# A change to a kernel

A Trainium2 kernel in Tile. Each change is traced through the code before it is run; then its result is given, and at the end why.

## The inputs

From the reference program:

~~~python
D_MODEL = 2048
BATCH = 1
SEQ = 256
DEPTH = 1
N_MEM = 256
MIX_W = D_MODEL // 2
GLA_HEADS = 4
GLA_DV = MIX_W // GLA_HEADS
GLA_DK = GLA_DV // 2
GLA_RANK = 16
GLA_TAU = 16.0
GLA_CHUNK = 64
SB_HEADS = 8
SB_DH = MIX_W // SB_HEADS
SB_BLOCK = 128
MEM_HEADS = 4
MEM_DH = MIX_W // MEM_HEADS
N_BRANCH = 3
D_FF = int(math.ceil(8 * D_MODEL / 3 / 256) * 256)
EPS = 1e-6
SPLIT_SIZES = [
    GLA_HEADS * GLA_DK,
    GLA_HEADS * GLA_DK,
    GLA_HEADS * GLA_DV,
    GLA_HEADS * GLA_DV,
    GLA_RANK,
    SB_HEADS * SB_DH,
    SB_HEADS * SB_DH,
    SB_HEADS * SB_DH,
    MEM_HEADS * MEM_DH,
    N_BRANCH * D_MODEL,
]
IN_W = int(sum(SPLIT_SIZES))
SPLIT_POINTS = [int(p) for p in np.cumsum(SPLIT_SIZES)[:-1]]
kernel_name = "hybrid_gla_stickbreaking_memxattn_gated"
_drawn_inputs = setup_inputs
def setup_inputs(seed: int = 0) -> dict:
    key = jax.random.key(seed)
    ks = jax.random.split(key, 24)
    L, D = DEPTH, D_MODEL
    def w(k, shape, fan_in):
        return jax.random.normal(k, shape, jnp.float32) * (fan_in ** -0.5)
    def gain(k, shape):
        return 1.0 + 0.02 * jax.random.normal(k, shape, jnp.float32)
    return {
        "x": jax.random.normal(ks[0], (BATCH, SEQ, D), jnp.float32),
        "mem": jax.random.normal(ks[1], (BATCH, N_MEM, D), jnp.float32),
        "attn_norm": gain(ks[2], (L, D)),
        "w_in": w(ks[3], (L, D, IN_W), D),
        "gla_w_a2": w(ks[4], (L, GLA_RANK, GLA_HEADS * GLA_DK), GLA_RANK),
        "gla_b_a": 0.1 * jax.random.normal(ks[5], (L, GLA_HEADS * GLA_DK), jnp.float32),
        "gla_out_norm": gain(ks[6], (L, GLA_DV)),
        "w_br_gla": w(ks[7], (L, GLA_HEADS * GLA_DV, D), GLA_HEADS * GLA_DV),
        "sb_q_norm": gain(ks[8], (L, SB_DH)),
        "sb_k_norm": gain(ks[9], (L, SB_DH)),
        "w_br_sb": w(ks[10], (L, SB_HEADS * SB_DH, D), SB_HEADS * SB_DH),
        "mem_norm": gain(ks[11], (L, D)),
        "w_mem_kv": w(ks[12], (L, D, 2 * MEM_HEADS * MEM_DH), D),
        "mem_q_norm": gain(ks[13], (L, MEM_DH)),
        "mem_k_norm": gain(ks[14], (L, MEM_DH)),
        "w_br_mem": w(ks[15], (L, MEM_HEADS * MEM_DH, D), MEM_HEADS * MEM_DH),
        "w_o": w(ks[16], (L, D, D), D),
        "ffn_norm": gain(ks[17], (L, D)),
        "w_gate_up": w(ks[18], (L, D, 2 * D_FF), D),
        "w_down": w(ks[19], (L, D_FF, D), D_FF),
    }
def setup_inputs(seed=0):
    import zlib
    import numpy as np
    out = dict(_drawn_inputs(seed))
    spreads = {}
    factors = {'attn_norm': 3.408,
     'gla_b_a': 4.056,
     'gla_out_norm': 8.0,
     'sb_q_norm': 29.378,
     'sb_k_norm': 25.3,
     'mem_norm': 8.0,
     'mem_q_norm': 8.0,
     'mem_k_norm': 8.0,
     'ffn_norm': 12.112}
    for name, (base, spread) in spreads.items():
        noise = np.random.default_rng([zlib.crc32(name.encode()), seed]).standard_normal(out[name].shape)
        drawn = base * np.exp(spread * noise) if base else spread * noise
        out[name] = __import__('jax').numpy.asarray(drawn.astype(out[name].dtype))
    for name, factor in factors.items():
        out[name] = (out[name] * factor).astype(out[name].dtype)
    return out
~~~

## The kernel

This version passes the check below. Parts that the changes do not touch are left out, as marked.

~~~python
from contextlib import ExitStack
import numpy as np
import concourse.bass as bass
import concourse.tile as tile
from concourse import mybir
from concourse._compat import with_exitstack
F32 = mybir.dt.float32
F32R = mybir.dt.float32r
I32 = mybir.dt.int32
AF = mybir.ActivationFunctionType
ALU = mybir.AluOpType
AX = mybir.AxisListType
P = 128
T = 256
D = 2048
KD = D // P
NB = 512
KG = 4
MIX = 1024
GH, GDK, GDV, GR, GC = 4, 128, 256, 16, 64
SH, SD = 8, 128
MH, MD = 4, 256
# ... lines 23 to 28 stand in the diff
VECS = {
    "mem_norm": 16,
    "attn_norm": 16,
    "ffn_norm": 16,
    "mem_k_norm": 2,
    "mem_q_norm": 2,
    "gla_out_norm": 2,
    "sb_q_norm": 1,
# ... lines 37 to 43 left out
def constants():
    i, j = np.arange(P)[:, None], np.arange(P)[None, :]
    same = (i // GC) == (j // GC)
    blocks = [
# ... lines 48 to 51 left out
        np.ones((P, P), bool),
        (i <= j) & same,
        (i > j) & same,
        (i // GC) == np.arange(P // GC)[None, :],
    ]
    scale = [1, 1, 1, 1, 1, 1 / TAU, 1 / TAU, 1 / TAU]
    return np.concatenate([b.astype(np.float32) * np.float32(s) for b, s in zip(blocks, scale)], 1)
@with_exitstack
def trunk(ctx: ExitStack, tc: tile.TileContext, a, out):
    nc = tc.nc
# ... lines 62 to 73 stand in the diff
        return ps.tile([P, NB], F32, tag="tmp", name="tmp", bufs=4)
    background = []
    def step():
        while background:
            try:
                return next(background[0])
            except StopIteration:
                background.pop(0)
    def flush():
        while background:
            step()
    def pipelined(stages, n, gap):
        for r in range(n + gap * (len(stages) - 1)):
            for i in reversed(range(len(stages))):
                j = r - gap * i
                if 0 <= j < n:
                    stages[i](j)
                    yield
    def split(hi, lo, src, scale=None):
        if scale is None:
            act.copy(hi, src)
            dve.tensor_tensor(lo, src, hi.bitcast(F32), op=ALU.subtract)
        else:
            act.activation(hi, src, AF.Copy, scale=scale)
            dve.scalar_tensor_tensor(lo, src, scale, hi.bitcast(F32), op0=ALU.mult, op1=ALU.subtract)
    def rsqrt_mean(ss, n, width):
        m = small.tile([P, width], F32, name="rs_m", bufs=4)
        dve.tensor_scalar(m[:], ss, 1.0 / n, EPS, op0=ALU.mult, op1=ALU.add)
        h = small.tile([P, width], I32, name="rs_h", bufs=4)
        dve.tensor_scalar(h[:], m[:].bitcast(I32), 1, None, op0=ALU.logical_shift_right)
        yi = small.tile([P, width], I32, name="rs_i", bufs=4)
        dve.tensor_scalar(yi[:], h[:], float(0x5F3759DF), -1.0, op0=ALU.subtract, op1=ALU.mult)
        y = yi[:].bitcast(F32)
        for k in range(4):
            t = small.tile([P, width], F32, name="rs_t", bufs=4)
            dve.scalar_tensor_tensor(t[:], y, -0.5, y, op0=ALU.mult, op1=ALU.mult)
            dve.tensor_tensor(t[:], t[:], m[:], op=ALU.mult)
            yn = small.tile([P, width], F32, name=f"rs_y{k}", bufs=4)
            dve.scalar_tensor_tensor(yn[:], t[:], 1.5, y, op0=ALU.add, op1=ALU.mult)
# ... lines 113 to 120 stand in the diff
        sizes += [min(KG, nk - k) for k in range(sum(sizes), nk, KG)]
        k0 = 0
        for n in sizes:
# ... lines 124 to 134 stand in the diff
                    for j in range(m):
                        xh, xl = xp[g + j]
                        k = k0 + g + j
                        pe.matmul(o[t][:], xh[:, s], wh[:, j], start=k == 0, stop=False)
                        pe.matmul(o[t][:], xh[:, s], wl[:, j], start=False, stop=False)
                        pe.matmul(o[t][:], xl[:, s], wh[:, j], start=False, stop=k == nk - 1)
# ... lines 141 to 161 stand in the diff
        for t in range(2):
            x = loads()[:].rearrange("p g n -> p (g n)")
            nc.sync.dma_start(x, src[t * P : (t + 1) * P, :])
            act.activation(x, x, AF.Square, accum_out=ss[:, t : t + 1])
            yield
        y = rsqrt_mean(ss[:], D, 2)
        dve.tensor_copy(r[:], y)
        dve.tensor_scalar(n[:], y, -1.0, None, op0=ALU.mult)
    def evac(dst, o, rstd):
        for t in range(2):
            act.activation(dst[:, t], o[t][:], AF.Copy, scale=rstd[:, t : t + 1])
    def project(dst, xs, w, c0, rstd):
        for n in range(0, MIX, NB):
            evac(dst[:, :, n : n + NB], gemm(xs, w, c0 + n), rstd)
    def normed_T(dst, src, heads, dim, gain, scratch):
        ss = small.tile([P, 2, heads], F32, name="hn_ss")
        for t in range(2):
            for n in range(0, MIX, NB):
                sq = scratch()
                act.activation(sq[:], src[:, t, n : n + NB], AF.Square)
                dve.tensor_reduce(
                    ss[:, t, n // dim : (n + NB) // dim],
                    sq[:].rearrange("p (h d) -> p h d", d=dim),
                    axis=AX.X,
                    op=ALU.add,
                )
            yield
        y = rsqrt_mean(ss[:].rearrange("p t h -> p (t h)"), dim, 2 * heads)
        for t in range(2):
            v = src[:, t].rearrange("p (h d) -> p h d", h=heads)
            dve.tensor_tensor(
                v, v, y[:, t * heads : (t + 1) * heads].unsqueeze(2).to_broadcast([P, heads, dim]), op=ALU.mult
            )
            yield
        yield
        e = dim // P
        for c in range(0, 8, 2 * e):
            for q in range(e):
                p = tmp()
                for i in range(2):
                    ch = c + q + i * e
                    for t in range(2):
                        transpose(p[:, i * T + t * P : i * T + (t + 1) * P], src[:, t, ch * P : (ch + 1) * P])
                d = dst[:, c + q : c + q + e + 1 : e, :]
                dve.tensor_scalar(
                    d, p[:].rearrange("p (c t) -> p c t", c=2), gain[:, q : q + 1], None, op0=ALU.mult
                )
# ... lines 209 to 215 stand in the diff
        i += cols
# ... lines 217 to 222 stand in the diff
    def pair(name):
        t = main.tile([P, 2, 2, MIX], F32, tag="resid", name=name)
        return t[:, 0], t[:, 1]
    def chunks(t):
        return t.rearrange("p a b -> p (a b)").rearrange("p (c t) -> p c t", c=8)
    mk, mkT = section("mk", "a"), chunks(section("mkT", "b")[:])
# ... lines 229 to 235 stand in the diff
    def load_consts():
        r = loads()[:].rearrange("p g n -> p (g n)")
        nc.sync.dma_start(r[:, :C_W], a["consts"])
        act.copy(cst[:], r[:, :C_R])
        act.copy(cr[:], r[:, C_R:C_W])
        yield
    o = gemm(mems, w_kv, 0, first=(1, 1, 2))
# ... lines 243 to 249 stand in the diff
    dve.tensor_scalar(g_sqs[:], gain["sb_q_norm"], SD**-0.5, None, op0=ALU.mult)
    background += [token_rstd("mem", a["mem"], r_mem, nr_mem), load_consts()]
    o1 = gemm(mems, w_kv, NB)
    flush()
    evac(mk[:, :, :NB], o, r_mem)
    evac(mk[:, :, NB:], o1, r_mem)
    def load_x():
        for k in range(0, KD, 2):
            xs[k]()
            yield
    background.append(normed_T(mkT, mk, MH, MD, g_mk, lambda: mempool.tile([P, NB], F32, name="hn_sq", tag="hn")))
    background.append(load_x())
    background.append(token_rstd("x", a["x"], r_x, nr_x))
    project(mv, mems, w_kv, MIX, r_mem)
    flush()
    xs = [x() for x in xs]
    mempool.release()
    att = tc.alloc_tile_pool(name="att", bufs=2)
    def ring(tag, bufs, dtype=F32):
        return att.tile([P, NB], dtype, tag=tag, name=tag, bufs=bufs)
    def ra():
        return ring("ra", 4)
    def rb():
        return ring("rb", 2)
    def rc():
# ... lines 275 to 282 stand in the diff
        s = tmp()
        sv = s[:].rearrange("p (t m) -> p t m", t=2)
        for t in range(2):
            for e in range(2):
                c = 2 * h + e
                pe.matmul(sv[:, t], mqT[:, c, t * P : (t + 1) * P], mkT[:, c, :], start=e == 0, stop=e == 1)
        mx = small.tile([P, 2], F32, name="mx")
        dve.tensor_reduce(mx[:], sv, axis=AX.X, op=ALU.max)
        dve.tensor_scalar(mx[:], mx[:], -(MD**-0.5), None, op0=ALU.mult)
        m_pr[h] = pr = ra()[:].rearrange("p (a b) -> p a b", a=2)
        sm = small.tile([P, 2], F32, name="sm")
        for t in range(2):
            act.activation(
                pr[:, t], sv[:, t], AF.Exp, bias=mx[:, t : t + 1], scale=MD**-0.5, accum_out=sm[:, t : t + 1]
            )
        dve.reciprocal(sm[:], sm[:])
        for t in range(2):
            dve.tensor_scalar(pr[:, t], pr[:, t], sm[:, t : t + 1], None, op0=ALU.mult)
    def m_turn(h):
        pr = m_pr.pop(h)
        pt = tmp()
        for m in range(2):
            for t in range(2):
                transpose(pt[:, m * T + t * P : m * T + (t + 1) * P], pr[:, t, m * P : (m + 1) * P])
        m_prT[h] = prT = rb()[:].rearrange("p (a b) -> p a b", a=2)
        act.copy(prT.rearrange("p m t -> p (m t)"), pt[:])
    def m_out(h):
        prT = m_prT.pop(h)
        o = tmp()
        for e in range(2):
            for m in range(2):
                pe.matmul(
                    o[:, e * T : (e + 1) * T],
# ... lines 316 to 320 left out
        split(*(x[:, 2 * h : 2 * h + 2].rearrange("p c t -> p (c t)") for x in o_mem), o[:])
    mq = section("mq", "d")
    project(mq, xs, w_in, O_MQ, r_x)
    background.append(normed_T(mqT, mq, MH, MD, g_mq, ra))
# ... lines 325 to 337 left out
    project(sv_, xs, w_in, O_SV, r_x)
    o_sb = outT()
# ... lines 340 to 344 left out
    def s_scores(h):
        z = tmp()
        pe.matmul(z[:, 0:T], skT[:, h, 0:P], sqT[:, h, :], start=True, stop=True)
        pe.matmul(z[:, T:W], skT[:, h, P:T], sqT[:, h, P:T], start=True, stop=True)
        s_l[h] = ls = ra()
        act.activation(ls[:, :W], z[:, :W], AF.Abs)
        act.activation(ls[:, :W], ls[:, :W], AF.Exp, scale=-1.0)
        act.activation(ls[:, :W], ls[:, :W], AF.Ln, bias=1.0)
        nl = rb()
        dve.scalar_tensor_tensor(nl[:, :W], z[:, :W], 0.0, ls[:, :W], op0=ALU.max, op1=ALU.add)
        dve.scalar_tensor_tensor(ls[:, :W], z[:, :W], 0.0, ls[:, :W], op0=ALU.min, op1=ALU.subtract)
        dve.tensor_tensor(diagonal(nl), diagonal(nl), strict2, op=ALU.mult)
        s_n[h] = nh, nlo = rc(), rd()
        split(nh[:, :W], nlo[:, :W], nl[:, :W])
    def s_rest(h):
        ls = s_l[h]
        r = tmp()
        for i, n in enumerate(s_n.pop(h)):
            pe.matmul(r[:, :W], later, n[:, :W], start=i == 0, stop=False)
            pe.matmul(r[:, P:T], ones, n[:, T:W], start=False, stop=i == 1)
        dve.tensor_tensor(ls[:, :W], ls[:, :W], r[:, :W], op=ALU.subtract)
        act.activation(ls[:, :W], ls[:, :W], AF.Exp)
        dve.tensor_tensor(diagonal(ls), diagonal(ls), strict2, op=ALU.mult)
    def s_out(h):
        ls = s_l.pop(h)
        o = tmp()
        pe.matmul(o[:, 0:T], sv_[:, 0, h * SD : (h + 1) * SD], ls[:, 0:T], start=True, stop=False)
        pe.matmul(o[:, P:T], sv_[:, 1, h * SD : (h + 1) * SD], ls[:, T:W], start=False, stop=True)
        split(o_sb[0][:, h], o_sb[1][:, h], o[:, :T])
    flush()
    background.append(pipelined((s_scores, s_rest, s_out), SH, 1))
    gqk, gv = section("gqk", "a"), section("gv", "d")
    project(gqk, xs, w_in, O_GQ, r_x)
    project(gv, xs, w_in, O_GV, r_x)
    a2 = att.tile([GR, 512], F32, name="a2", bufs=1)
# ... lines 380 to 392 stand in the diff
            pe.matmul(p[:, :T], hi[:, j], xl, start=False, stop=False)
            pe.matmul(p[:, :T], lo[:, j], xh, start=False, stop=k0 + j == KD - 1)
    gaT = att.tile([GR, T], F32, name="gaT", bufs=1)
    dve.tensor_copy(gaT[:], p[:GR, :T])
    flush()
    def sigmoid(dst, o, t, table):
        if table:
            act.activation(dst, o, AF.Sigmoid, scale=r_x[:, t : t + 1])
        else:
            act.activation(dst, o, AF.Exp, scale=nr_x[:, t : t + 1])
            dve.tensor_scalar(dst, dst, 3e38, None, op0=ALU.min)
# ... lines 404 to 410 stand in the diff
    gr = section("gr", "b")
    def gla():
        for t in range(2):
            u = tmp()
            pe.matmul(u[:], gaT[:, t * P : (t + 1) * P], a2[:], start=True, stop=True)
            ls = ra()
            dve.scalar_tensor_tensor(ls[:], u[:], r_x[:, t : t + 1], ba[:], op0=ALU.mult, op1=ALU.add)
            e = rb()
            act.activation(e[:], ls[:], AF.Abs)
            act.activation(e[:], e[:], AF.Exp, scale=-1.0)
            act.activation(e[:], e[:], AF.Ln, bias=1.0)
            dve.scalar_tensor_tensor(ls[:], ls[:], 0.0, e[:], op0=ALU.min, op1=ALU.subtract)
            lh, ll = rc(), rd()
            split(lh[:], ll[:], ls[:])
            yield
            yield
            yield
            b, bl, dc = tmp(), tmp(), tmp()
            for dst, w in ((b, tri), (bl, rest)):
                pe.matmul(dst[:], w, lh[:], start=True, stop=False)
                pe.matmul(dst[:], w, ll[:], start=False, stop=True)
            for h in range(GH):
                for i, l in enumerate((lh, ll)):
# ... lines 434 to 438 left out
            act.activation(ke[:], b[:], AF.Exp, scale=-1.0)
            act.activation(kd[:], bl[:], AF.Exp)
            dec = small.tile([P, 2 * GH], F32, name="g_dec")
            act.activation(dec[:], dc[:, : 2 * GH], AF.Exp)
            dve.scalar_tensor_tensor(qe[:], gqk[:, t, :512], GDK**-0.5, qe[:], op0=ALU.mult, op1=ALU.mult)
            dve.tensor_tensor(ke[:], gqk[:, t, 512:], ke[:], op=ALU.mult)
            dve.tensor_tensor(kd[:], gqk[:, t, 512:], kd[:], op=ALU.mult)
            yield
            yield
            turned = []
            for src in (qe, ke):
                p = tmp()
                for h in range(GH):
                    transpose(p[:, h * P : (h + 1) * P], src[:, h * GDK : (h + 1) * GDK])
                turned.append(rb()[:].rearrange("p (h t) -> p h t", h=GH))
                dve.tensor_copy(turned[-1].rearrange("p h t -> p (h t)"), p[:])
                yield
            qeT, keT = turned
            yield
            p = tmp()
            for h in range(GH):
                pe.matmul(p[:, h * P : (h + 1) * P], keT[:, h], qeT[:, h], start=True, stop=True)
            sT = ra()[:].rearrange("p (h t) -> p h t", h=GH)
            nc.gpsimd.memset(sT, 0.0)
# ... lines 463 to 469 stand in the diff
            vh = [gv[:, t, h * GDV : (h + 1) * GDV] for h in range(GH)]
            for c in range(2):
                s = slice(c * GC, (c + 1) * GC)
                for h in range(GH):
                    if c == 0:
                        pe.matmul(ov[h], sT[:, h], vh[h], start=h % 2 == 0, stop=False, skip_group_check=True)
                    if (t, c) != (0, 0):
                        pe.matmul(ov[h][s], qeT[:, h, s], S[h][:], start=False, stop=c == 1, skip_group_check=True)
                if (t, c) != (1, 1):
                    d = [tmp(), tmp()]
                    for h in range(GH):
                        dh = d[h // 2][:, h % 2 * GDV : (h % 2 + 1) * GDV]
# ... lines 482 to 484 left out
                        else:
                            f = dec[:, 2 * h + c : 2 * h + c + 1]
                            dve.scalar_tensor_tensor(S[h][:], S[h][:], f, dh, op0=ALU.mult, op1=ALU.add)
                    yield
                    yield
            for h in range(GH):
                act.activation(og[:, h], ov[h], AF.Square, accum_out=ss[:, h : h + 1])
                dve.tensor_copy(og[:, h], ov[h])
            y = rsqrt_mean(ss[:], GDV, GH)
            yield
            dve.tensor_tensor(og[:], og[:], y.unsqueeze(2).to_broadcast([P, GH, GDV]), op=ALU.mult)
            yield
            ogf = og[:].rearrange("p h d -> p (h d)")
            dve.tensor_tensor(ogf, ogf, gr[:, t], op=ALU.mult)
            yield
            g_og.append(ogf)
    def gla_T():
        o_gla.extend(outT())
        for t, ogf in enumerate(g_og):
            for c in range(0, 8, 4):
                for e_ in range(2):
                    p = tmp()
# ... lines 507 to 509 left out
                    split(
                        *(x[:, c + e_ : c + e_ + 3 : 2, t * P : (t + 1) * P] for x in o_gla),
                        p[:, :T].rearrange("p (c t) -> p c t", c=2),
                        g_gla[:, e_ : e_ + 1],
                    )
                    yield
    for n in range(0, MIX, NB):
        o = gemm(xs, w_in, O_GR + n)
        if n == 0:
# ... lines 519 to 535 stand in the diff
                for q in range(2):
                    i = n // P + c + q
# ... lines 538 to 627 stand in the diff
    def cols(v):
        return np.ascontiguousarray(v.reshape(-1, P).T)
    v = {k: np.asarray(x)[0] for k, x in inputs.items()}
    arrays = {
        "x": v["x"],
        "xT": np.ascontiguousarray(v["x"].T),
        "mem": v["mem"],
        "memT": np.ascontiguousarray(v["mem"].T),
        "gla_b_a": np.ascontiguousarray(np.broadcast_to(v["gla_b_a"], (P, v["gla_b_a"].size))),
        "consts": constants(),
    }
    def tiled(w):
# ... lines 640 to 651 stand in the diff
        for n, x in arrays.items()
    }
    out = nc.dram_tensor("out", (T, D), F32, kind="ExternalOutput").ap()
    with tile.TileContext(nc) as tc:
        trunk(tc, a, out)
    r = run_bass_kernel_spmd(nc, [{f"in_{n}": x for n, x in arrays.items()}], core_ids=[0])
    return r.results[0]["out"][None]
~~~

## The check

Each version is built for the chip and then run in the instruction-level simulator with its race detector on. The run must end, and the outputs must be finite and agree with the reference within bounds. A version can fail by a data race, a semaphore race, a deadlock, NaN or inf, wrong values, a read of memory that it has not written, or a refusal by the build. The simulator fills memory that was never written with NaN and refuses most reads of bytes that still belong to an earlier tile. Tile gives a tile its slot at its first write; tiles of one tag take their slots in the order in which the code first writes them, while other ready work may be reordered; a deadlock over slots is found when the kernel is built.

## Change 1, to the kernel above

~~~diff
--- before.py
+++ after.py
@@ -23,6 +23,7 @@
 FF = 5632
 EPS = 1e-6
 TAU = 16.0
+SP = KG
 A_GA = 3072
 O_GQ, O_GK, O_GV, O_GR, O_SQ = 0, 512, 1024, 2048, 3072
 O_SK, O_SV, O_MQ, O_G = O_SQ + MIX, O_SQ + 2 * MIX, O_SQ + 3 * MIX, O_SQ + 4 * MIX
@@ -62,12 +63,23 @@
     PS = bass.MemoryType.PSUM
     dve, act, pe = nc.vector, nc.scalar, nc.tensor
     const = ctx.enter_context(tc.tile_pool(name="const", bufs=1))
-    wp = ctx.enter_context(tc.tile_pool(name="wp", bufs=4))
+    IT = 2 * NB
+    dram = ctx.enter_context(tc.tile_pool(name="dram", bufs=1, space=bass.MemoryType.DRAM))
+    rings = {"raw": [], "w": []}
+    turn = {"raw": 0, "w": 0}
+    def widen(name, raw, w):
+        pool = ctx.enter_context(tc.tile_pool(name=name, bufs=1, side="right", reuse_waits="tile"))
+        rings["raw"] += [(pool, raw)] * raw
+        rings["w"] += [(pool, w)] * w
+    def buffer(kind):
+        r = rings[kind]
+        turn[kind] += 1
+        return r[turn[kind] % len(r)]
+    widen("ring1", 3, 4)
     small = ctx.enter_context(tc.tile_pool(name="small", bufs=2))
     main = ctx.enter_context(tc.tile_pool(name="main", bufs=1))
     xpool = ctx.enter_context(tc.tile_pool(name="xpool", bufs=1))
     ps = ctx.enter_context(tc.tile_pool(name="ps", bufs=4, space=PS))
-    act.preload_act_table_set("natural_log_exp_and_others")
     def acc():
         return ps.tile([P, NB], F32, tag="acc", name="acc", bufs=4)
     def tmp():
@@ -113,8 +125,14 @@
             y = yn[:]
         return y
     def loads():
-        return wp.tile([P, KG, NB], F32, tag="raw", name="raw", bufs=3)
-    def gemm(xs, w, c0, row0=0, first=()):
+        pool, n = buffer("raw")
+        return pool.tile([P, KG, NB], F32, tag="raw", name="raw", bufs=n)
+    def parts():
+        pool, n = buffer("w")
+        return [pool.tile([P, IT], F32R, tag=f"w{x}", name=f"w{x}", bufs=n) for x in "hl"]
+    def piece():
+        return kit.tile([P, NB], F32, tag="cv", name="cv", bufs=8)
+    def gemm(xs, w, c0, row0=0, first=(), load=nc.sync.dma_start):
         o = [acc() for _ in range(2)]
         nk = len(xs)
         sizes = list(first)
@@ -124,11 +142,10 @@
             xp = [x() if callable(x) else x for x in xs[k0 : k0 + n]]
             raw = loads()
             r0 = row0 + k0
-            nc.sync.dma_start(raw[:, :n], w[c0 // NB, :, r0 : r0 + n])
+            load(raw[:, :n], w[c0 // NB, :, r0 : r0 + n])
             for g in range(0, n, 2):
                 m = min(2, n - g)
-                wh = wp.tile([P, 2, NB], F32R, tag="whi", name="whi")
-                wl = wp.tile([P, 2, NB], F32R, tag="wlo", name="wlo")
+                wh, wl = (x[:].rearrange("p (k n) -> p k n", k=2) for x in parts())
                 split(wh[:, :m], wl[:, :m], raw[:, g : g + m])
                 for t in range(2):
                     s = slice(t * P, (t + 1) * P)
@@ -141,21 +158,149 @@
                 step()
             k0 += n
         return o
+    def sgemm(xs, forms, w, blks, row0=0, late=False, plus=None):
+        nk = len(xs)
+        o = {(t, j): acc() for t in range(2) for j in range(2)}
+        x0, x1 = tmp(), tmp()
+        c, q, loaded, begun = {}, {}, {}, set()
+        def load(j, k):
+            raw = loads()
+            n = min(KG, nk - k)
+            nc.sync.dma_start(raw[:, :n], w[blks[j], :, row0 + k : row0 + k + n])
+            return raw
+        def mm(dst, xp, wh, wl, last):
+            xh, xl = xp
+            pe.matmul(dst[:], xh, wh, start=id(dst) not in begun, stop=False, skip_group_check=True)
+            begun.add(id(dst))
+            pe.matmul(dst[:], xh, wl, start=False, stop=False, skip_group_check=True)
+            pe.matmul(dst[:], xl, wh, start=False, stop=last, skip_group_check=True)
+        def half(raw, g):
+            wh, wl = (x[:].rearrange("p (k n) -> p k n", k=2) for x in parts())
+            split(wh, wl, raw[:, g : g + 2])
+            return wh, wl
+        def prod(dst, left, b, last, *sums):
+            for g in (0, 2):
+                for to, of in sums:
+                    dve.tensor_tensor(q[to][:, g : g + 2], q[to][:, g : g + 2], q[of][:, g : g + 2], op=ALU.add)
+                wh, wl = half(q[b], g)
+                for i in range(2):
+                    mm(dst, left[g + i], wh[:, i], wl[:, i], last and (g, i) == (2, 1))
+                step()
+        def single(h, t):
+            return [[x[:, t * P : (t + 1) * P] for x in xs[h * SP + i]] for i in range(SP)]
+        def formed(f):
+            return [[x[:, f, i] for x in forms] for i in range(SP)]
+        def keep(at):
+            c[at] = piece()
+            act.copy(c[at][:], x0[:])
+        def p1():
+            q[21] = load(0, SP)
+            prod(x0, single(1, 0), 21, False)
+            keep((0, 0))
+        def p2(last):
+            q[11] = load(0, 0)
+            prod(o[0, 0], single(0, 0), 11, last)
+        def p3(last):
+            q[12] = load(1, 0)
+            prod(o[0, 1], formed(0), 12, last)
+        def q4(last):
+            prod(o[1, 0], single(0, 1), 11, last, (11, 12))
+        def p5():
+            q[22] = load(1, SP)
+            prod(x1, formed(1), 21, True, (21, 22))
+        def p6():
+            prod(x0, formed(2), 12, False, (22, 12), (12, 21))
+            keep((0, 1))
+        def p7():
+            prod(x0, formed(3), 22, True)
+            keep((1, 0))
+            c[1, 1] = piece()
+            dve.tensor_tensor(c[1, 1][:], x1[:], c[1, 0][:], op=ALU.subtract)
+            dve.tensor_tensor(c[0, 1][:], x1[:], c[0, 1][:], op=ALU.subtract)
+            for at, p in (plus or {}).items():
+                dve.tensor_tensor(c[at][:], c[at][:], p, op=ALU.add)
+        def rest(j, k, last):
+            if (j, k) not in loaded:
+                raw = load(j, k)
+                loaded.update({(j, k + g): (raw, g) for g in (0, 2)})
+            wh, wl = half(*loaded[j, k])
+            for t in range(2):
+                for i in range(2):
+                    xp = [x[:, t * P : (t + 1) * P] for x in xs[k + i]]
+                    mm(o[t, j], xp, wh[:, i], wl[:, i], (t, j) in last and i == 1)
+            step()
+        r0, r1 = ([(rest, j, k) for k in range(2 * SP, nk, 2)] for j in range(2))
+        if late:
+            seq = [(p1,), (p2,), *r0[:2], *r1[:2], (p5,), (p3,), *r0[2:3], (p6,), *r0[3:], (p7,), (q4,), *r1[2:]]
+        else:
+            seq = [x for n, p in enumerate((p1, p5, p3, p6)) for x in ((p,), *r0[n : n + 1])]
+            seq += [(p2,), (p7,), *r1[:1], (q4,), *r1[1:]]
+        into = {p2: [(0, 0)], p3: [(0, 1)], q4: [(1, 0)]}
+        todo = [into.get(f[0], [(t, f[1]) for t in range(2)] if len(f) > 1 else []) for f in seq]
+        done = []
+        for n, (f, *args) in enumerate(seq):
+            left = {at for later in todo[n + 1 :] for at in later}
+            last = [at for at in todo[n] if at not in left]
+            f(*args, *([last] if args else [bool(last)] if f in into else []))
+            for j in range(2):
+                if j not in done and (1, 1) in c and not {(0, j), (1, j)} & left:
+                    done.append(j)
+                    def result(t, dst=None, cols=slice(0, NB), j=j):
+                        d = c[t, j][:] if dst is None else dst
+                        dve.tensor_tensor(d[:, cols], o[t, j][:, cols], c[t, j][:, cols], op=ALU.add)
+                        return d[:, cols]
+                    yield j, result
+    def make_forms(parts, place):
+        def add(dst, a, b, op=ALU.add):
+            dve.tensor_tensor(dst, a, b, op=op)
+        def make():
+            a = {}
+            for k in range(2):
+                for i in range(2):
+                    at = piece()
+                    a[i, k] = at[:].rearrange("p (k t) -> p k t", k=SP)
+                    n = 0
+                    for h, l in parts:
+                        m = h.shape[1]
+                        lo, hi = max(k * SP, n), min((k + 1) * SP, n + m)
+                        if lo < hi:
+                            add(
+                                a[i, k][:, lo - k * SP : hi - k * SP],
+                                *(x[:, lo - n : hi - n, i * P : (i + 1) * P].bitcast(F32) for x in (h, l)),
+                            )
+                        n += m
+                yield
+            a11, a12, a21, a22 = a[0, 0], a[0, 1], a[1, 0], a[1, 1]
+            add(a21, a22, a21, ALU.subtract)
+            add(a22, a12, a22, ALU.subtract)
+            add(a12, a21, a12, ALU.subtract)
+            add(a11, a11, a12)
+            yield
+            for f, s in enumerate((a11, a21, a12, a22)):
+                split(place[0][:, f], place[1][:, f], s)
+                if f % 2:
+                    yield
+        background.append(make())
+        return place
     def transpose(dst, src):
         pe.transpose(dst, src, ident)
-    def load_T(pool_, name, src, gain, stage):
-        hi = pool_.tile([P, KD, T], F32R, name=f"{name}h", tag=f"{name}h", bufs=1)
-        lo = pool_.tile([P, KD, T], F32R, name=f"{name}l", tag=f"{name}l", bufs=1)
-        have = set()
+    def load_T(tiles, src, gain, stage):
+        have, at = set(), []
+        for h, l in tiles:
+            at += [(h[:, k], l[:, k]) for k in range(h.shape[1])]
         def chunk(k):
             if k not in have:
                 g, G = (k, 1) if k < 2 else (k // 2 * 2, 2)
                 have.update(range(g, g + G))
-                r = stage.tile([P, 2, T], F32, name="xraw", tag="xraw", bufs=3)
-                nc.sync.dma_start(r[:, :G], src[g * P : (g + G) * P, :].rearrange("(g p) t -> p g t", p=P))
+                r = stage.tile([P, 2, T], F32, name="xraw", tag="xraw", bufs=6)
+                (nc.scalar if g == 0 and src is a["memT"] else nc.sync).dma_start(
+                    r[:, :G], src[g * P : (g + G) * P, :].rearrange("(g p) t -> p g t", p=P)
+                )
+                if g == 0 and src is a["memT"]:
+                    first()
                 for j in range(G):
-                    split(hi[:, g + j], lo[:, g + j], r[:, j], gain[:, g + j : g + j + 1])
-            return hi[:, k], lo[:, k]
+                    split(*at[g + j], r[:, j], gain[:, g + j : g + j + 1])
+            return at[k]
         return [lambda k=k: chunk(k) for k in range(KD)]
     def token_rstd(name, src, r, n):
         ss = const.tile([P, 2], F32, name=f"{name}_ss")
@@ -209,7 +354,9 @@
                 yield
     w_in, w_kv = a["w_in"], a["w_mem_kv"]
     vecs = const.tile([P, sum(VECS.values())], F32, name="vecs")
-    nc.sync.dma_start(vecs[:], a["vecs"])
+    def first():
+        nc.scalar.dma_start(vecs[:], a["vecs"])
+        act.preload_act_table_set("natural_log_exp_and_others")
     gain, i = {}, 0
     for n, cols in VECS.items():
         gain[n] = vecs[:, i : i + cols]
@@ -217,6 +364,7 @@
     g_mem, g_attn, g_ffn = gain["mem_norm"], gain["attn_norm"], gain["ffn_norm"]
     g_mk, g_mq, g_sk = gain["mem_k_norm"], gain["mem_q_norm"], gain["sb_k_norm"]
     g_gla = gain["gla_out_norm"]
+    opool = tc.alloc_tile_pool(name="opool", bufs=2)
     sec = tc.alloc_tile_pool(name="sec", bufs=1)
     def section(name, tag):
         return sec.tile([P, 2, MIX], F32, tag=tag, name=name)
@@ -229,7 +377,14 @@
     mv, mqT = pair("mv_mqT")
     mqT = chunks(mqT)
     mempool = tc.alloc_tile_pool(name="mempool", bufs=2)
-    mems = load_T(mempool, "mT", a["memT"], g_mem, mempool)
+    zeros = mempool.tile([P, NB], mybir.dt.bfloat16, name="zeros", bufs=1)
+    dve.memset(zeros[:], 0.0)
+    idle = tmp()
+    for _ in range(8):
+        pe.matmul(idle[:], zeros[:, :P], zeros[:], start=True, stop=True)
+    def outT():
+        return [opool.tile([P, 8, T], F32R, tag=f"o{x}", name=f"o{x}") for x in "hl"]
+    mems = load_T([outT(), outT()], a["memT"], g_mem, mempool)
     cst = const.tile([P, C_R], F32, name="cst")
     cr = const.tile([P, R_W], F32R, name="cr")
     r_mem, nr_mem, r_x, nr_x = (const.tile([P, 2], F32, name=n) for n in ("r_mem", "nr_mem", "r_x", "nr_x"))
@@ -243,7 +398,8 @@
     ident = cst[:, C_ID : C_ID + P]
     strict = cst[:, C_STRICT : C_STRICT + P]
     causal = cst[:, C_CAUSAL : C_CAUSAL + P]
-    xs = load_T(xpool, "xT", a["xT"], g_attn, mempool)
+    xtiles = [xpool.tile([P, KD, T], F32R, name=f"xT{x}", tag=f"xT{x}") for x in "hl"]
+    xs = load_T([xtiles], a["xT"], g_attn, mempool)
     ind = cr[:, R_IND : R_IND + 2]
     later, ones, tri, rest = (cr[:, i : i + P] for i in (R_LATER, R_ONES, R_TRI, R_REST))
     g_sqs = const.tile([P, 1], F32, name="g_sqs")
@@ -275,8 +431,6 @@
         return ring("rc", 2, F32R)
     def rd():
         return ring("rd", 2, F32R)
-    def outT():
-        return [att.tile([P, 8, T], F32R, tag=f"o{x}", name=f"o{x}", bufs=2) for x in "hl"]
     o_mem = outT()
     m_pr, m_prT = {}, {}
     def m_scores(h):
@@ -380,13 +534,12 @@
     nc.scalar.dma_start(a2[:], a["gla_w_a2"])
     ba = att.tile([P, 512], F32, name="ba", bufs=1)
     nc.scalar.dma_start(ba[:], a["gla_b_a"])
-    raw = wp.tile([P, KD, P], F32, tag="raw", name="raw_a", bufs=3)
-    nc.sync.dma_start(raw[:], a["w_ga"])
+    raw = loads()[:].rearrange("p g n -> p (g n)").rearrange("p (k n) -> p k n", k=KD)
+    nc.sync.dma_start(raw, a["w_ga"])
     p = tmp()
     for k0 in range(0, KD, 8):
-        hi = wp.tile([P, 8, P], F32R, tag="whi", name="whi_a")
-        lo = wp.tile([P, 8, P], F32R, tag="wlo", name="wlo_a")
-        split(hi[:], lo[:], raw[:, k0 : k0 + 8])
+        hi, lo = (x[:].rearrange("p (k n) -> p k n", k=8) for x in parts())
+        split(hi, lo, raw[:, k0 : k0 + 8])
         for j in range(8):
             xh, xl = xs[k0 + j]
             pe.matmul(p[:, :T], hi[:, j], xh, start=k0 + j == 0, stop=False)
@@ -404,7 +557,7 @@
             act.activation(dst, dst, AF.Ln, bias=1.0)
             act.activation(dst, dst, AF.Exp, scale=-1.0)
     def gate():
-        return att.tile([P, NB], F32, tag="sg", name="sg", bufs=2)
+        return att.tile([P, NB], F32, tag="sg", name="sg", bufs=2)[:]
     S = [att.tile([P, GDV], F32, name=f"S{h}", bufs=1) for h in range(GH)]
     o_gla, g_og = [], []
     causal4 = causal.bitcast(I32).unsqueeze(1).to_broadcast([P, GH, P])
@@ -463,7 +616,7 @@
             dve.copy_predicated(sT, causal4, p[:].rearrange("p (h t) -> p h t", h=GH))
             yield
             yield
-            og = att.tile([P, GH, GDV], F32, name="g_og", tag="g_og", bufs=2)
+            og = opool.tile([P, GH, GDV], F32, name="g_og", tag="g_og")
             ss = small.tile([P, GH], F32, name="g_ss")
             o = [tmp(), tmp()]
             ov = [o[h // 2][:, h % 2 * GDV : (h % 2 + 1) * GDV] for h in range(GH)]
@@ -519,17 +672,18 @@
             background.append(gla())
         for t in range(2):
             sg = gate()
-            sigmoid(sg[:], o[t][:], t, False)
+            sigmoid(sg, o[t][:], t, False)
             v = gr[:, t, n : n + NB]
             act.activation(v, o[t][:], AF.Copy, scale=r_x[:, t : t + 1])
-            dve.tensor_tensor(v, v, sg[:], op=ALU.mult)
+            dve.tensor_tensor(v, v, sg, op=ALU.mult)
     def to_chunks(src, n, hi, lo, gain):
+        yield
         for c in range(0, 4, 2):
             p = tmp()
             for q in range(2):
                 for t in range(2):
                     i = n + (c + q) * P
-                    transpose(p[:, q * T + t * P : q * T + (t + 1) * P], src[:, t, i : i + P])
+                    transpose(p[:, q * T + t * P : q * T + (t + 1) * P], src[t][:, i : i + P])
             if gain is None:
                 split(*(x[:, c : c + 2].rearrange("p c t -> p (c t)") for x in (hi, lo)), p[:])
             else:
@@ -538,90 +692,130 @@
                     split(hi[:, c + q], lo[:, c + q], p[:, q * T : (q + 1) * T], gain[:, i : i + 1])
             yield
     merged = main.tile([P, 2, D], F32, name="merged", tag="resid")
-    def merge(branch, oT, w_br, first, last=False):
-        xo = [(oT[0][:, k], oT[1][:, k]) for k in range(8)]
-        for n in range(0, D, NB):
-            g = gemm(xs, w_in, O_G + branch * D + n)
-            sg = [gate() for _ in range(2)]
-            for t in range(2):
-                sigmoid(sg[t][:], g[t][:], t, not first)
-            y = gemm(xo, w_br, n)
-            for t in range(2):
-                m = merged[:, t, n : n + NB]
-                if first:
-                    dve.tensor_tensor(m, y[t][:], sg[t][:], op=ALU.mult)
-                else:
-                    dve.tensor_tensor(sg[t][:], y[t][:], sg[t][:], op=ALU.mult)
-                    dve.tensor_tensor(m, m, sg[t][:], op=ALU.add)
-            if last:
-                ms.extend(turned_merged(n))
-    def turned_merged(n):
-        i = n // NB
-        if i % 2 == 0:
-            tm.append(
-                outT()
-                if i == 0
-                else [sec.tile([P, 8, T], F32R, tag=tag, name=f"mT{tag}") for tag in "ab"]
-            )
-        part = [x[:, i % 2 * 4 : i % 2 * 4 + 4] for x in tm[-1]]
-        background.append(to_chunks(merged, n, *part, None))
-        return [(part[0][:, k], part[1][:, k]) for k in range(4)]
-    tm = []
-    ms = []
-    merge(2, o_mem, a["w_br_mem"], True)
+    def merge(g, y, n, first):
+        for t in range(2):
+            m = merged[:, t, n : n + NB]
+            if first:
+                dve.tensor_tensor(m, y[t][:], g[t], op=ALU.mult)
+            else:
+                dve.tensor_tensor(g[t], y[t][:], g[t], op=ALU.mult)
+                dve.tensor_tensor(m, m, g[t], op=ALU.add)
+    def pairs(t):
+        return [(t[0][:, k], t[1][:, k]) for k in range(8)]
+    xo = pairs(o_mem)
+    for n in range(0, D, NB):
+        g = gemm(xs, w_in, O_G + n)
+        sg = [gate() for _ in range(2)]
+        for t in range(2):
+            sigmoid(sg[t], g[t][:], t, False)
+        merge(sg, gemm(xo, a["w_br_mem"], n), n, True)
     flush()
+    att.release()
+    sec.release()
+    widen("ring2", 2, 1)
+    kit = mrg = tc.alloc_tile_pool(name="mrg", bufs=1, reuse_waits="tile")
+    def form_tiles(name):
+        return [kit.tile([P, 4, SP, P], F32R, name=f"{name}{x}", bufs=1) for x in "hl"]
+    sx = make_forms([xtiles], form_tiles("sx"))
     background.append(gla_T())
-    merge(1, o_sb, a["w_br_sb"], False)
-    flush()
-    merge(0, o_gla, a["w_br_gla"], False, True)
+    tm, later_on = [], []
+    for b, w_br in ((1, "w_br_sb"), (0, "w_br_gla")):
+        if b == 0:
+            flush()
+        xo = pairs((o_gla, o_sb)[b])
+        for n0 in range(0, D, 2 * NB):
+            gs = []
+            k = (b * D + n0) // NB
+            for _, result in sgemm(xs, sx, a["w_gate"], (k, k + 1), late=b == 1 and n0 == 0):
+                gs.append([result(t) for t in range(2)])
+                for t in range(2):
+                    act.activation(gs[-1][t], gs[-1][t], AF.Sigmoid, scale=r_x[:, t : t + 1])
+            if b == 0 and n0 > 0:
+                sm_ = make_forms(tm[:1], form_tiles("sx"))
+            for n, g in zip((n0, n0 + NB), gs):
+                merge(g, gemm(xo, a[w_br], n), n, False)
+                if b == 0:
+                    if n == n0:
+                        tm.append(outT())
+                    part = [x[:, n // NB % 2 * 4 : n // NB % 2 * 4 + 4] for x in tm[-1]]
+                    (background if len(tm) == 1 else later_on).append(
+                        to_chunks([merged[:, t] for t in range(2)], n, *part, None)
+                    )
+    background += later_on
+    ms = pairs(tm[0]) + pairs(tm[1])
     hh = xpool.tile([P, KD, T], F32R, name="hh", tag="xTh")
     hl = xpool.tile([P, KD, T], F32R, name="hl", tag="xTl")
     x2 = None
+    x2d = dram.tile([P, 2, D], F32, name="x2d")
     ss = small.tile([P, 2, 4], F32, name="x2_ss", bufs=1)
-    for n in range(0, D, NB):
-        xr = att.tile([P, 2, NB], F32, name="xr", tag="g_og", bufs=2)
-        nc.sync.dma_start(xr[:], a["x"][:, n : n + NB].rearrange("(t p) n -> p t n", p=P))
-        o = gemm(ms, a["w_o"], n)
-        if x2 is None:
-            x2 = main.tile([P, 2, D], F32, name="x2", tag="resid")
-        for t in range(2):
-            dve.tensor_tensor(x2[:, t, n : n + NB], xr[:, t], o[t][:], op=ALU.add)
-            act.activation(xr[:, t], x2[:, t, n : n + NB], AF.Square, accum_out=ss[:, t, n // NB : n // NB + 1])
-        k = n // P
-        background.append(to_chunks(x2, n, hh[:, k : k + 4], hl[:, k : k + 4], g_ffn))
+    for n0 in range(0, D, 2 * NB):
+        xr = []
+        for n in (n0, n0 + NB):
+            xr.append(opool.tile([P, 2, NB], F32, name="xr", tag="g_og"))
+            nc.sync.dma_start(xr[-1][:], a["x"][:, n : n + NB].rearrange("(t p) n -> p t n", p=P))
+        plus = {(t, j): xr[j][:, t] for t in range(2) for j in range(2)}
+        for j, result in sgemm(ms, sm_, a["w_o"], (n0 // NB, n0 // NB + 1), late=n0 == 0, plus=plus):
+            if x2 is None:
+                x2 = main.tile([P, 2, D], F32, name="x2", tag="resid")
+            n = n0 + j * NB
+            for t in range(2):
+                v = result(t, x2[:, t, n : n + NB])
+                act.activation(xr[j][:, t], v, AF.Square, accum_out=ss[:, t, n // NB : n // NB + 1])
+                nc.gpsimd.dma_start(x2d[:, t, n : n + NB], v)
+            k = n // P
+            background.append(
+                to_chunks([x2[:, t] for t in range(2)], n, hh[:, k : k + 4], hl[:, k : k + 4], g_ffn)
+            )
     hs = [(hh[:, k], hl[:, k]) for k in range(KD)]
     s2 = small.tile([P, 2], F32, name="s2")
     dve.tensor_reduce(s2[:], ss[:], axis=AX.X, op=ALU.add)
     r2 = const.tile([P, 2], F32, name="r2")
     dve.tensor_copy(r2[:], rsqrt_mean(s2[:], D, 2))
-    att.release()
-    sec.release()
-    ffn = ctx.enter_context(tc.tile_pool(name="ffn", bufs=1))
-    def hidden():
-        return [ffn.tile([P, 4, T], F32R, name=f"f{x}", bufs=7) for x in "hl"]
+    mrg.release()
+    opool.release()
+    kit = ctx.enter_context(tc.tile_pool(name="ffn", bufs=1, reuse_waits="tile"))
+    widen("ring3", 0, 1)
+    sf = make_forms([(hh, hl)], form_tiles("sf"))
     NF = FF // NB
-    for part in (range(0, 6), range(6, NF)):
-        fs = []
-        for j in part:
-            g = gemm(hs, a["w_gate_up"], j * NB)
-            sg = ffn.tile([P, 2, NB], F32, name="f_s", bufs=2)
+    for part in (range(0, 4), range(4, 8), range(8, NF)):
+        fs, tiles = [], []
+        for i in part:
+            for j, result in sgemm(hs, sf, a["w_gate_up"], (i, NF + i), late=i == 0):
+                if j == 0:
+                    g = [result(t) for t in range(2)]
+                    for t in range(2):
+                        act.activation(g[t], g[t], AF.Silu, scale=r2[:, t : t + 1])
+                    continue
+                u = [result(t) for t in range(2)]
+                for t in range(2):
+                    dve.scalar_tensor_tensor(u[t], u[t], r2[:, t : t + 1], g[t], op0=ALU.mult, op1=ALU.mult)
+            f = [kit.tile([P, 4, T], F32R, name=f"f{x}", bufs=4) for x in "hl"]
+            background.append(to_chunks(u, 0, *f, None))
+            tiles.append(f)
+            fs += [(f[0][:, k], f[1][:, k]) for k in range(4)]
+            if len(tiles) == 2:
+                sd = main.tile([P, 2, 4, SP, P], F32R, name="sd", tag="resid")
+                sd = make_forms(tiles, [sd[:, 0], sd[:, 1]])
+        final = part[-1] == NF - 1
+        if final:
+            x2s = [kit.tile([P, D], F32, tag=f"sf{x}", name="x2s", bufs=1) for x in "hl"]
             for t in range(2):
-                act.activation(sg[:, t], g[t][:], AF.Silu, scale=r2[:, t : t + 1])
-            u = gemm(hs, a["w_gate_up"], FF + j * NB)
-            for t in range(2):
-                dve.scalar_tensor_tensor(sg[:, t], u[t][:], r2[:, t : t + 1], sg[:, t], op0=ALU.mult, op1=ALU.mult)
-            f = hidden()
-            background.append(to_chunks(sg, 0, *f, None))
-            fs += [(f[0][:, k], f[1][:, k]) for k in range(4)]
-        for n in range(0, D, NB):
-            o = gemm(fs, a["w_down"], n, row0=4 * part[0])
-            for t in range(2):
-                half = NB // 2 if part[-1] == NF - 1 and n + NB == D else NB
-                for c in range(n, n + NB, half):
-                    v = x2[:, t, c : c + half]
-                    dve.tensor_tensor(v, v, o[t][:, c - n : c - n + half], op=ALU.add)
-                    if part[-1] == NF - 1:
-                        nc.sync.dma_start(out[t * P : (t + 1) * P, c : c + half], v)
+                nc.gpsimd.dma_start(x2s[t][:], x2d[:, t])
+        for n0 in range(0, D, 2 * NB):
+            plus = None
+            if final:
+                plus = {(t, j): x2s[t][:, n0 + j * NB : n0 + (j + 1) * NB] for t in range(2) for j in range(2)}
+            blks = (n0 // NB, n0 // NB + 1)
+            for j, result in sgemm(fs, sd, a["w_down"], blks, row0=4 * part[0], plus=plus):
+                n = n0 + j * NB
+                for t in range(2):
+                    if not final:
+                        nc.gpsimd.dma_start(x2d[:, t, n : n + NB], result(t), accum_op=ALU.add)
+                        continue
+                    width = NB // 2 if n + NB == D else NB
+                    for c in range(0, NB, width):
+                        v = result(t, cols=slice(c, c + width))
+                        nc.sync.dma_start(out[t * P : (t + 1) * P, n + c : n + c + width], v)
 def kernel(**inputs):
     import concourse.bacc as bacc
     from concourse.bass_utils import run_bass_kernel_spmd
@@ -640,12 +834,17 @@
         k, n = w.shape
         return np.ascontiguousarray(w.reshape(k // P, P, n // NB, NB).transpose(2, 1, 0, 3))
     w = v["w_in"]
-    arrays["w_in"] = tiled(np.concatenate([w[:, :A_GA], w[:, A_GA + GR :]], 1))
     arrays["w_ga"] = np.ascontiguousarray(w[:, A_GA : A_GA + P].reshape(KD, P, P).transpose(1, 0, 2))
+    w = np.concatenate([w[:, :A_GA], w[:, A_GA + GR :]], 1)
+    arrays["w_in"] = tiled(np.concatenate([w[:, :O_G], w[:, O_G + 2 * D :]], 1))
+    arrays["w_gate"] = tiled(w[:, O_G : O_G + 2 * D])
     arrays["gla_w_a2"] = v["gla_w_a2"]
     arrays["vecs"] = np.concatenate([cols(v[n]) for n in VECS], 1)
-    for n in ("w_mem_kv", "w_br_gla", "w_br_sb", "w_br_mem", "w_o", "w_gate_up", "w_down"):
+    for n in ("w_mem_kv", "w_br_gla", "w_br_sb", "w_br_mem"):
         arrays[n] = tiled(v[n])
+    arrays["w_o"] = tiled(v["w_o"])
+    arrays["w_gate_up"] = tiled(v["w_gate_up"])
+    arrays["w_down"] = tiled(v["w_down"])
     nc = bacc.Bacc("TRN2", target_bir_lowering=False, num_devices=1)
     a = {
         n: nc.dram_tensor(f"in_{n}", x.shape, mybir.dt.from_np(x.dtype), kind="ExternalInput").ap()
~~~

### Trace

1. Hunks in order.
- `SP = KG`: a constant, 4.
- Pools: `wp` goes; `rings`, `widen`, `buffer` and a DRAM pool arrive. `widen("ring1", 3, 4)` gives three raw entries.
- `loads`/`parts`/`piece`: tags `raw`, `wh`, `wl`, `cv`.
- `sgemm`: a 2x2 product with seven multiplications; four `acc` banks, two `tmp` banks, raws held in `q`.
- `make_forms`: left-operand combinations, four `cv` pieces.
- `load_T`, `first`, `zeros`: staging, the vecs load and table preload, eight warm-up matmuls.
- `opool`: takes `outT`, `g_og`, `xr`.
- Merge, `w_o` and FFN rewritten over `sgemm`; `widen("ring2", 2, 1)` and `widen("ring3", 0, 1)`; `x2` also goes to DRAM `x2d`.
- Host: `w_gate` split off `w_in`.

2. Algebra. Is the seven-product scheme right? `make` yields form0 = A11+A22-A21-A12, form1 = A22-A21, form2 = A22-A21-A12, form3 = A12-A22. `p1`: x0 = A12·B21, kept as c00. `p5`: `(21, 22)` makes q21 = B21+B22, so x1 = (A22-A21)(B21+B22). `p6`: q22 = B22+B12, q12 = B12+B21+B22, x0 += form2·q12, kept as c01. `p7`: x0 += form3·q22, kept as c10. `q4`: q11 = B11+q12, o10 = A21·q11.
Expanding: c10 = A22B21-A21B12-A21B21-A21B22, and o10+c10 = A21B11+A22B21. c11 = x1-c10 = A21B12+A22B22. x1-c01 = A21B12-A22B12+A12B12+A12B22, and o01 = form0·B12 turns that into A11B12+A12B22. All four blocks are right.

3. PSUM flags. Does a second product into x0 restart it? `start=id(dst) not in begun` is true only at the first matmul into each tile. The skill's PSUM page says a matmul without `first_mm` adds where the bit is set, so x0 accumulates through `p1`, `p6`, `p7`. The tiles stay referenced by `o`, `x0` and `x1`, so no id repeats within a call. Each subtraction has one PSUM input. Closed.

4. Gate weights. Branch 2's gate was at O_G+2D of the joined matrix; `np.concatenate([w[:, :O_G], w[:, O_G + 2 * D :]], 1)` moves it to O_G, and `gemm(xs, w_in, O_G + n)` reads there. `w_gate` holds branches 0 and 1, and `k = (b * D + n0) // NB` gives 4, 6 and 0, 2. Closed.

5. Loads in the ordinary `sgemm` order, nk = 16: 1 q21 (`p1`), 2 rest(0,8), 3 q22 (`p5`), 4 q12 (`p3`), 5 rest(0,12), 6 q11 (`p2`), 7 rest(1,8), 8 rest(1,12). After `ring2` the raw list has five entries, indices 0,1,2 in ring1 (three slots) and 3,4 in ring2 (two slots). Load i+5 goes to the pool of load i. Load 6 can take load 1's slot: q21 was last read in `p6`, written before `p2`. Load 7 has load 2's slot, load 8 has q22's, finished in `p7`. The following call's load 9 has q12's, finished in `q4`. This order never blocks.

6. Loads in the late order: `(p1,), (p2,), *r0[:2], *r1[:2], (p5,), (p3,), *r0[2:3], (p6,), ...`. Load 1 q21, 2 q11, 3 rest(0,8), 4 rest(1,8), 5 q22, 6 q12. At load 6, q21 is still to be read by `(12, 21)` in `p6`, q11 by `(11, 12)` in `q4`, and q22 by `p6` and `p7`. All of these need q12 itself. Only loads 3 and 4 are finished. Can load 6 always reach one of their slots? It may use only the pool of its own list entry, so it depends on the index s of load 1.
- s=0: 1,2,3 in ring1; 6 in ring1; load 3's slot is free.
- s=1: 1,2 in ring1, 3,4 in ring2, 5 in ring1; 6 in ring1, which holds q21, q11, q22: none can go.
- s=2: 1 in ring1, 2,3 in ring2, 4,5 in ring1; load 4's slot is free.
- s=3: 1,2 in ring2; 6 in ring2, holding q21 and q11: none can go.
- s=4: 1 in ring2, 2,3,4 in ring1, 5 in ring2; 6 in ring2, holding q21 and q22: none can go.

7. Which s occur? The late calls are the first gate call, the first `w_o` call and the first FFN call. Between the first two: four gate `sgemm`s of 8 loads and eight `gemm(xo, ...)` of nk = 8, two loads each: 32+16 = 48, or 3 modulo 5. From the `w_o` start to the FFN start: two `sgemm`s, 16 loads, or 1 modulo 5. `widen("ring3", 0, 1)` adds no raw entry. So the three starts are s, s+3, s+4.
For s=0 the second is 3, blocked. For s=2 the second is 0 but the third is 1, blocked. For s=1, 3 or 4 the first is blocked. No start is good for all three, so the hidden lines before the gate cannot rescue it unless they alter the rings.

8. Actual count, taking the left-out lines 325 to 337 as the sq and sk projections (16 loads): first gemm 6, token_rstd mem 2, consts 1, o1 4, mv 8, token_rstd x 2, mq 8, sq and sk 16, sv 8, gqk and gv 16, w_ga 1, gr 8, memory merge 4·(4+2) = 24; total 104. `turn` is incremented first, so the first gate load is 105, s=0. The `w_o` call starts at 153, s=3. Its q21 and q11 occupy both ring2 slots, and q12 at turn 158 (index 3) must go to ring2.

9. Can reordering open it? Load 7 of the first late call (index 1, ring1) finds q21, q11 and q12 there, but `p6`'s sums need only loaded data and can run ahead, freeing q21; that one opens. At `w_o` q12's DMA is the first write that needs the slot. q21's release waits for `q[12] += q[21]`, and q11's for `q[11] += q[12]`, both reading the bytes of that DMA. No other ready work can free either slot. The cycle is true on every schedule.

10. Remaining places. Pool releases nest: att, sec, then mrg, opool. `cv` has eight buffers against four gate results plus four forms: enough. In part 3, nk = 12 gives r0 at k = 8, 10 only, and the slices cover both. `x2d` is written, accumulated and read through Tile tiles, so its DMAs are ordered by semaphores. The full SBUF total cannot be formed from the printed lines.

11. Weighing. Arithmetic, flags and weight layout hold. The two-pool raw ring with the late load order leaves q12 of the first `w_o` call waiting for slots that only q12's own consumers free. The forecast is a slot deadlock found at build; a space refusal is possible but unsupported.

Verdict before the run: it deadlocks (chance of passing: 8 in 100).

### Result

The version deadlocked.

~~~text
DeadlockException: Deadlock detected!
Tile xr_7006 (needed by I-7007, InstDMACopy from kernel.py::755) is waiting for a slot of tag 'g_og' of pool 'opool' (bufs=2); all of that tag's slots are held by xr_6641, xr_6643.
Tile raw_6817 (needed by I-6818, InstDMACopy from kernel.py::169) is waiting for a slot of tag 'raw' (without tag= or offset=, a tile's tag is its name) of pool 'ring2' (bufs=2); all of that tag's slots are held by raw_6651, raw_6682.
Tile raw_7049 (needed by I-7050, InstDMACopy from kernel.py::169) is waiting for a slot of tag 'raw' (without tag= or offset=, a tile's tag is its name) of pool 'ring1' (bufs=3); all of that tag's slots are held by raw_6793, raw_6957, raw_7016.
If the tiles on a line above must be live at the same time, raise bufs= for their tag or give some of them another tag.
  line 854, in kernel: with tile.TileContext(nc) as tc:
~~~

## Trying a fix

Steps 6, 8 and 9 found this fault. `raw_6817` is q12 of the first `w_o` call, while `raw_6651` and `raw_6682` are q21 and q11, holding both `ring2` slots. `raw_7049` and `xr_7006` wait behind it. The late order must load q12 fifth and consume held raws before later loads.

~~~diff
--- before.py
+++ after.py
@@ -232,5 +232,5 @@
         r0, r1 = ([(rest, j, k) for k in range(2 * SP, nk, 2)] for j in range(2))
         if late:
-            seq = [(p1,), (p2,), *r0[:2], *r1[:2], (p5,), (p3,), *r0[2:3], (p6,), *r0[3:], (p7,), (q4,), *r1[2:]]
+            seq = [(p1,), (p2,), *r0[:2], (step,), (step,), (p5,), (p3,), (p6,), *r0[2:], (p7,), (q4,), *r1]
         else:
             seq = [x for n, p in enumerate((p1, p5, p3, p6)) for x in ((p,), *r0[n : n + 1])]
~~~

Loads become q21, q11, rest(0,8), q22, q12, rest(0,12), rest(1,8), rest(1,12). Each load finds the load five places earlier consumed, whatever the starting index, including across calls. The two bare `step` calls keep eight background steps before `p5`; the FFN forms need seven for form 1. No memory is added. Remaining risks are a later fault hidden by the build failure, such as the DRAM accumulation. Chance of passing: 71 in 100.

The patched version passed the check.

The pass confirms that the reordered late sequence removes the deadlock in the build and the simulator; it was not run on a chip. The patch cures the fault. It moves `*r1[:2]` from before `p5`, where two bare `step` calls now stand, to the end, and `*r0[2:3]` from before `p6` to after it. The cause's "must load q12 fifth" is too strong: the first gate call opened with q12 sixth. The rotation in `buffer` remains, so another load order needs the same test.

## Why change 1 failed

The rule, from the way Tile gives out slots and from the message: a slot frees only after its tile's last access, so the build stops when each slot that a load may take waits for that load. Before the change, `wp` was the only pool for `raw`, with `bufs=3`, and `gemm` split each raw in the iteration that loaded it. No raw was held for a later load.

On a chip. The build stops while the instructions are being ordered, so no program exists and nothing reaches a chip.

The trace in hindsight. Steps 6 to 9 decided it, and they hold. Step 8 took the sq and sk projections from left-out lines as 16 loads; step 7's argument over all five starts did not need that, and the message agrees with start 3, two raws in ring2 with a third waiting. Step 9's claim that the first gate call opens is settled: the build reached `w_o`. The third late call in its original order was never reached by the failing build. On step 10's open space sum, the patched version keeps every pool and passed. The trace named no second fault, and none showed.

To carry over. Where tiles of a tag stay held while later ones are loaded, list for each load order which held tiles occupy the slots that the next load may take, and check that one can be released without that load. With a fixed rotation over several pools, only the slots of the next load's pool count, at every starting index that can occur.
